# A change to a kernel

A Trainium2 kernel in raw Bass for eight cores. Each change is traced through the code before it is run; then its result is given, and at the end why.

## The inputs

From the reference program:

~~~python
D_MODEL = 1024
BATCH = 8
SEQ = 2048
DEPTH = 1
DEC_BATCH = 128
DEC_SEQ = 1
MIX_WIDTH = 2 * D_MODEL
CONV_CH = MIX_WIDTH // 2
CONV_GROUPS = 16
SHORT_CONV_W = 3
SSM_CH = MIX_WIDTH - CONV_CH
SSM_HEAD_DIM = 64
SSM_HEADS = SSM_CH // SSM_HEAD_DIM
SSM_GROUPS = 2
SSM_STATE = 128
SSM_CONV_W = 4
SSM_CHUNK = 128
XBC_CH = SSM_CH + 2 * SSM_GROUPS * SSM_STATE
IN_COLS = 3 * CONV_CH + SSM_CH + XBC_CH + SSM_HEADS
D_FF = 4 * D_MODEL
ALPHA = (2 * DEPTH) ** 0.25
BETA = (8 * DEPTH) ** -0.25
LN_EPS = 1e-5
RMS_EPS = 1e-5
def setup_inputs(seed: int = 0) -> dict:
    key = jax.random.key(seed)
    ks = jax.random.split(key, 32)
    f32 = jnp.float32
    nrm = lambda k, shape, s: jax.random.normal(k, shape, f32) * s
    dt0 = jnp.exp(jax.random.uniform(ks[20], (DEPTH, SSM_HEADS), f32, np.log(1e-3), np.log(1e-1)))
    return {
        'x_prompt': nrm(ks[0], (BATCH, SEQ, D_MODEL), 1.0),
        'x_sample': nrm(ks[1], (DEC_BATCH, DEC_SEQ, D_MODEL), 1.0),
        'state_conv': nrm(ks[2], (DEPTH, DEC_BATCH, SHORT_CONV_W - 1, CONV_CH), 1.0),
        'state_ssm_conv': nrm(ks[3], (DEPTH, DEC_BATCH, SSM_CONV_W - 1, XBC_CH), 1.0),
        'state_ssm': nrm(ks[4], (DEPTH, DEC_BATCH, SSM_HEADS, SSM_HEAD_DIM, SSM_STATE), 0.1),
        'c_prompt': nrm(ks[5], (BATCH, D_MODEL), 1.0),
        'c_sample': nrm(ks[6], (DEC_BATCH, D_MODEL), 1.0),
        'w_ada': nrm(ks[7], (DEPTH, D_MODEL, 6 * D_MODEL), 0.1 * D_MODEL ** -0.5),
        'b_ada': nrm(ks[8], (DEPTH, 6 * D_MODEL), 0.01),
        'w_in': nrm(ks[9], (DEPTH, D_MODEL, IN_COLS), D_MODEL ** -0.5),
        'conv_w': nrm(ks[10], (DEPTH, SHORT_CONV_W, CONV_CH), SHORT_CONV_W ** -0.5),
        'conv_norm_w': 1.0 + nrm(ks[11], (DEPTH, CONV_CH), 0.02),
        'ssm_conv_w': nrm(ks[12], (DEPTH, SSM_CONV_W, XBC_CH), SSM_CONV_W ** -0.5),
        'ssm_conv_b': nrm(ks[13], (DEPTH, XBC_CH), 0.01),
        'dt_bias': dt0 + jnp.log(-jnp.expm1(-dt0)),
        'a_log': jnp.log(jax.random.uniform(ks[14], (DEPTH, SSM_HEADS), f32, 1.0, 16.0)),
        'd_skip': 1.0 + nrm(ks[15], (DEPTH, SSM_HEADS), 0.02),
        'ssm_norm_w': 1.0 + nrm(ks[16], (DEPTH, SSM_CH), 0.02),
        'w_out': nrm(ks[17], (DEPTH, MIX_WIDTH, D_MODEL), BETA * MIX_WIDTH ** -0.5),
        'ln1_g': 1.0 + nrm(ks[18], (DEPTH, D_MODEL), 0.02),
        'ln1_b': nrm(ks[19], (DEPTH, D_MODEL), 0.01),
        'w_up': nrm(ks[21], (DEPTH, D_MODEL, D_FF), D_MODEL ** -0.5),
        'w_down': nrm(ks[22], (DEPTH, D_FF, D_MODEL), BETA * D_FF ** -0.5),
        'ln2_g': 1.0 + nrm(ks[23], (DEPTH, D_MODEL), 0.02),
        'ln2_b': nrm(ks[24], (DEPTH, D_MODEL), 0.01),
    }
~~~

## The kernel

This version passes the check below. Parts that the changes do not touch are left out, as marked.

~~~python
import numpy as np
from contextlib import ExitStack
import concourse.bass as bass
import concourse.mybir as mybir
from concourse.bass_utils import run_bass_kernel_spmd
F32 = mybir.dt.float32
BF16 = mybir.dt.bfloat16
AF = mybir.ActivationFunctionType
ALU = mybir.AluOpType
AX = mybir.AxisListType
T = 2048
NS = 16
NTOK = T + NS
# ... lines 14 to 16 left out
NSLOT = 5
TILES = [(0, 512), (512, 512), (1024, 512), (1536, 512), (2048, 16)]
ORDER1 = [(0, 512), (512, 512), (1024, 512), (2048, 16), (1536, 512)]
ORDER2 = [(2048, 16), (0, 512), (512, 512), (1024, 512), (1536, 256), (1792, 256)]
V_BADA, V_CW, V_CNW, V_SCW, V_SCB = 0, 48, 72, 80, 128
V_L1G, V_L1B, V_L2G, V_L2B = 140, 148, 156, 164
V_DCH, V_ALCH, V_DTBCH, V_SNWCH = 172, 180, 188, 196
V_ALB, V_DTB, V_DSB = 204, 220, 236
NV = 252
C_ID, C_MLE, C_MGT, C_BONES, C_ONES, C_SEL = 0, 128, 256, 384, 512, 640
NC_ = 656
MASKED = -1e30
def bc(ap, shape):
    return ap.broadcast_to(shape)
def mm(pe, out, pairs):
    last = None
    for i, (l, m) in enumerate(pairs):
        last = pe.matmul(out, lhsT=l, rhs=m, start=(i == 0), stop=(i == len(pairs) - 1))
    return last
def heads(ap):
    return ap.rearrange("p (h x) -> p h x", x=64)
def build_program():
    nc = bass.Bass("TRN2", target_bir_lowering=False)
    din = lambda n, sh: nc.dram_tensor(n, sh, F32, kind="ExternalInput").ap()
    dout = lambda n, sh: nc.dram_tensor(n, sh, F32, kind="ExternalOutput").ap()
    xT_d = din("xT", [4, 128, 4096])
    xsT_d = din("xsT", [1024, NS])
    cT_d = din("cT", [1024, 17])
# ... lines 45 to 51 stand in the diff
    yT_d = dout("yT", [4, 128, 4096])
    ysT_d = dout("ysT", [1024, NS])
    ncp_d = dout("ncp", [128, 16])
    nscp_d = dout("nscp", [128, 36])
    nsp_d = dout("nsp", [128, 1024])
    ncs_d = dout("ncs", [128, 8 * NS * 2])
    nscs_d = dout("nscs", [128, 12 * NS * 3])
    nss_d = dout("nss", [NS, 128, 1024])
    with ExitStack() as es:
        sem = lambda n: es.enter_context(nc.semaphore(n))
        sb = lambda n, sh, dt=F32: es.enter_context(nc.sbuf_tensor("s_" + n, sh, dt))
        R1 = sb("R1", [128, 16 * NTOK], BF16)
# ... lines 64 to 66 left out
        vecs = sb("vecs", [128, NV])
        cst = sb("cst", [128, NC_])
        mod = sb("mod", [128, 48, 17])
        cTf = sb("cTf", [128, 8, 17])
        cTb = sb("cTb", [128, 8, 17], BF16)
        xs = sb("xs", [128, 8, NS])
        identb = sb("identb", [128, 128], BF16)
        bonesb = sb("bonesb", [128, 128], BF16)
        onesb = sb("onesb", [128, 128], BF16)
        DI = sb("DI", [128, 8, 128], BF16)
        maskb = sb("maskb", [128, 4, 128], BF16)
        dtb = sb("dtb", [128, 5, 256])
        zsS = sb("zsS", [128, 8, NS])
        aneg = sb("aneg", [128, 16])
        anegch = sb("anegch", [128, 8])
        wdt = sb("wdt", [128, 8, 16], BF16)
# ... lines 83 to 85 left out
        nscp_sb = sb("nscp_sb", [128, 12, 3])
        stc = sb("stc", [128, 8, NS, 2])
        stsc = sb("stsc", [128, 12, NS, 3])
        ncs_sb = sb("ncs_sb", [128, 8, NS, 2])
        nscs_sb = sb("nscs_sb", [128, 12, NS, 3])
# ... lines 91 to 98 stand in the diff
        R1f = R1.bitcast(F32)
        Ub32 = U.bitcast(F32)
        r2f = lambda off, n: R2[:, off:off + n]
        r2b = lambda off, n: R2b[:, 2 * off:2 * off + n]
        ident = cst[:, C_ID:C_ID + 128]
        mle = cst[:, C_MLE:C_MLE + 128]
        mgt = cst[:, C_MGT:C_MGT + 128]
        ones = cst[:, C_ONES:C_ONES + 128]
        blocks = []
# ... lines 108 to 122 stand in the diff
        for cb, h in ((1, 1), (2, 0), (2, 1), (3, 0), (3, 1)):
            B_OUT[cb, h] = addblk(D_OUT + 2 * cb + h)
        B_UP, B_DN = [], []
        for q in range(4):
            B_UP.append([addblk(D_MLP + 8 * q + i) for i in range(4)])
            B_DN.append([addblk(D_MLP + 8 * q + 4 + i) for i in range(4)])
        late_before = [8 + sum(LATE_ADA[:n]) for n in range(7)]
        late_end = [8] + [B_XBC[n + 1] for n in range(5)]
        d_vecs, d_cst, d_cT, d_xs, d_stc, d_stsc, d_wdt = (sem("d_" + n) for n in ("vecs", "cst", "cT", "xs", "stc", "stsc", "wdt"))
        d_w = [sem(f"d_w{i}") for i in range(NSLOT)]
        d_xin = [sem(f"d_xin{i}") for i in range(4)]
        d_st = [sem(f"d_st{i}") for i in range(4)]
        d_nss = [sem(f"d_nss{i}") for i in range(4)]
        d_out = sem("d_out")
        d_wo = [sem(f"d_wo{i}") for i in range(3)]
# ... lines 138 to 145 stand in the diff
        a_xt, a_btok, a_E, a_L, a_sbf, a_th, a_sq, a_rs = (sem(n) for n in ("a_xt", "a_btok", "a_E", "a_L", "a_sbf", "a_th", "a_sq", "a_rs"))
        v_xd, v_m, v_sadd, v_z, v_gate, v_fin, v_s0 = (sem(n) for n in ("v_xd", "v_m", "v_sadd", "v_z", "v_gate", "v_fin", "v_s0"))
        l_xw, l_ce, l_dec = sem("l_xw"), sem("l_ce"), sem("l_dec")
        sm_dve, sm_act, p_sT, v_rj, p_bcj, l_sd, v_st, p_zs, zs_ok, p_sn = (sem(n) for n in ("sm_dve", "sm_act", "p_sT", "v_rj", "p_bcj", "l_sd", "v_st", "p_zs", "zs_ok", "p_sn"))
        p_g, p_h, p_b, p_q, a_gcs, a_cB, a_sqc, a_rsc, v_pf, v_cA, v_gb, v_ymc, v_cz, l_ncp, l_ncs = (
            sem(n) for n in ("p_g", "p_h", "p_b", "p_q", "a_gcs", "a_cB", "a_sqc", "a_rsc", "v_pf", "v_cA", "v_gb", "v_ymc", "v_cz", "l_ncp", "l_ncs"))
        mm_o, v_xs, v_dns = (sem(n) for n in ("mm_o", "v_xs", "v_dns"))
        LN = [dict((n, sem(f"{n}{j}")) for n in ("v_x", "a_lsq", "p_mean", "p_msq", "v_stat", "a_rstd", "v_ln", "l_ln", "a_ln", "v_sv")) for j in range(2)]
        mm_up, a_rl, v_h, mm_dn, v_res = sem("mm_up"), sem("a_rl"), sem("v_h"), sem("mm_dn"), sem("v_res")
# ... lines 155 to 162 stand in the diff
        Btok = [R1[:, 5120 + i * 256:5376 + i * 256] for i in range(2)]
        A3 = R1[:, 5632:6400].rearrange("p (c x) -> p c x", x=48)
        acs3 = R1[0:48, 6400:8448]
        sqp = R1[:, 8448:10496].rearrange("p (k t) -> p k t", t=256)
        Lq = [R1f[:, 5248 + i * 512:5760 + i * 512].rearrange("p (h s) -> p h s", s=128) for i in range(2)]
        Eq = [R1f[:, 6272 + i * 512:6784 + i * 512].rearrange("p (h s) -> p h s", s=128) for i in range(2)]
        th = R1f[:, 7296:7808].rearrange("p (k t) -> p k t", t=256)
        zs = [r2f(4096 + i * 2048, 2048).rearrange("p (k t) -> p k t", t=256) for i in range(2)]
        sel = r2b(8192, 2048)[0:48, :].rearrange("p (h s) -> p h s", s=128)
        nsel = r2b(9216, 2048)[0:48, :].rearrange("p (h s) -> p h s", s=128)
        Mh = [r2b(10240 + i * 1024, 2048).rearrange("p (h s) -> p h s", s=128) for i in range(2)]
        CE = [r2b(12288 + i * 1024, 2048).rearrange("p (h s) -> p h s", s=128) for i in range(2)]
# ... lines 175 to 181 stand in the diff
        sqs = r2b(1024, 128).rearrange("p (k j) -> p k j", j=NS)
        BCtok = r2f(1088, 512)
        rhsj = [r2f(1600 + i * 512, 512) for i in range(2)]
        T1s = r2f(2624, 1024)
        Stb = [r2f(3648 + i * 1024, 1024).rearrange("p (k n) -> p k n", n=128) for i in range(4)]
        pful = [r2f(i * 2052, 2050) for i in range(2)]
        gcs = [r2f(4104 + i * 512, 512) for i in range(2)]
        cA = [r2f(5128 + i * 512, 512) for i in range(3)]
        cB = [r2f(6664 + i * 512, 512) for i in range(2)]
        gbcv = [r2f(7688 + i * 512, 512) for i in range(3)]
        sqb = [r2b(9224 + i * 256, 512) for i in range(3)]
        rsq = [r2f(9992 + i * 512, 512) for i in range(2)]
# ... lines 194 to 204 left out
        Vv = R1[:, 0:8 * NTOK].rearrange("p (k t) -> p k t", t=NTOK)
        HQ = R1[:, 8 * NTOK:16 * NTOK].rearrange("p (k t) -> p k t", t=NTOK)
        ysTr = ysT_d.rearrange("(k p) t -> p k t", p=128)
        iters = [(kb, cc, i) for kb in range(4) for cc in range(2) for i in range(5)]
        NI = len(iters)
        taps_before = [sum(2 if i < 4 else 3 for (_, _, i) in iters[:s]) for s in range(NI + 1)]
        full_before = [sum(1 for (_, _, i) in iters[:s] if i < 4) for s in range(NI + 1)]
        used_up = {}
# ... lines 213 to 221 stand in the diff
            for b, s in zip(B_CONV[kb], (p_g, p_h, p_b)):
                used_up[b] = (s, 10 * (kb + 1))
        for (cb, h), b in B_OUT.items():
            used_up[b] = (mm_o, 32 + 2 * (cb + 1))
        for q in range(4):
            for n in range(4):
                used_up[B_UP[q][n]] = (mm_up, 40 * q + 10 * (n + 1))
                used_up[B_DN[q][n]] = (mm_dn, 40 * q + 10 * (n + 1))
# ... lines 230 to 241 left out
        loaded = lambda b: (d_w[b % NSLOT], 16 * (b // NSLOT + 1))
        wslot = lambda b: ring[b % NSLOT]
        col = lambda b, kk, cc: wslot(b)[:, kk, cc * 128:(cc + 1) * 128]
        def load_blocks(pool, b0, b1):
            for b in range(b0, b1):
                if b >= NSLOT:
                    pool.wait_ge(*used_up[b - NSLOT])
                pool.dma_start(out=wslot(b)[:, :, :], in_=blocks[b]).then_inc(d_w[b % NSLOT], 16)
        def pe_program(pe):
            def modulation(blk0, blk1):
                for c in range(2 * blk0, 2 * blk1):
# ... lines 253 to 259 stand in the diff
            modulation(0, 8)
            for kx in range(12):
# ... lines 262 to 311 stand in the diff
                for j in range(4):
                    last = pe.matmul(pb[2][:, j * 128:(j + 1) * 128], lhsT=sel[:, 4 * q + j, :], rhs=acs3[:, c * 128:(c + 1) * 128], start=True, stop=True)
                last.then_inc(p_row, 1)
            def segs(c, q):
                if 4 * c + q >= 1:
                    pe.wait_ge(a_L, 4 * c + q)
                pe.matmul(pb[3][:, :], lhsT=identb[:], rhs=maskb[:], start=True, stop=False)
                pe.matmul(pb[3][:, :], lhsT=acs3[:, c * 128:(c + 1) * 128], rhs=nsel[:, 4 * q:4 * q + 4, :], start=False, stop=False)
                for j in range(4):
                    last = pe.matmul(pb[3][:, j * 128:(j + 1) * 128], lhsT=sel[:, 4 * q + j, :], rhs=acs3[:, c * 128:(c + 1) * 128], start=False, stop=(j == 3))
                last.then_inc(p_seg, 1)
            def gate_proj(c, u):
# ... lines 324 to 330 left out
                for cc in range(2):
                    last = mm(pe, pb[7][:, cc * 256:(cc + 1) * 256], [(col(B_Z[ku], kk, cc), Uv[:, kk, (c // 2) * 256:(c // 2 + 1) * 256]) for kk in range(8)])
# ... lines 333 to 338 left out
            def out_heads(m, g):
# ... lines 340 to 344 left out
                for kx in range(4 * g, 4 * g + 4):
                    cs = slice((kx % 4) * 128, (kx % 4 + 1) * 128)
                    pe.matmul(pb[4 + g][:, cs], lhsT=DI[:, kx, :], rhs=ymix[:, 8 + kx, m * 128:(m + 1) * 128], start=True, stop=False)
                    for h2 in range(2):
                        h = 2 * kx + h2
                        hs, ps = slice(h * 64, (h + 1) * 64), slice(h2 * 64, (h2 + 1) * 64)
                        pe.matmul(pb[4 + g][ps, cs], lhsT=xdt[m % 2][:, hs], rhs=Mh[m % 2][:, h, :], start=False, stop=False)
                        last = pe.matmul(pb[4 + g][ps, cs], lhsT=Sbf[:, hs], rhs=CE[m % 2][:, h, :], start=False, stop=True)
                last.then_inc(p_y, 1)
            for c in range(18):
                m = c - 1
                if c < 16:
# ... lines 357 to 359 left out
                    for kx in range(8):
                        last = pe.transpose(out=pbb[0][:, kx * 128:(kx + 1) * 128], in_=ymix[:, 8 + kx, ts_], identity=identb[:])
# ... lines 362 to 364 left out
                    for g in range(2):
                        last = pe.transpose(out=pbb[1][:, 512 + g * 128:512 + (g + 1) * 128], in_=BCT[:, g, ts_], identity=identb[:])
# ... lines 367 to 369 left out
                    for g in range(2):
                        last = pe.matmul(pb[1][:, g * 128:(g + 1) * 128], lhsT=BCT[:, g, ts_], rhs=BCT[:, 2 + g, ts_], start=True, stop=True)
# ... lines 372 to 381 left out
                if c >= 3 and c % 2 == 1:
# ... lines 383 to 386 left out
                    for g in range(2):
                        last = mm(pe, pb[7][:, g * 256:(g + 1) * 256], [(onesb[:], sqp[:, 4 * g + kk, :]) for kk in range(4)])
# ... lines 389 to 393 left out
                if c == 16:
                    pe.wait_ge(v_z, 32)
                    for k in range(8):
                        last = mm(pe, pb[7][:, k * 16:(k + 1) * 16], [(col(B_Z[k // 2], kk, k % 2), Uv[:, kk, T:NTOK]) for kk in range(8)])
                    last.then_inc(p_zs, 1)
                if 1 <= c <= 16:
                    state(m, 1)
                    out_heads(m, 1)
# ... lines 402 to 408 stand in the diff
            last.then_inc(p_sT, 1)
            for j in range(NS):
                pe.wait_ge(v_rj, j + 1)
                if j >= 7:
                    pe.wait_ge(v_st, 4 * (j - 7) + 3)
                mm(pe, pb[1 + j % 7][:, :], [(ones[0:16, :], rhsj[j % 2][0:16, :])]).then_inc(p_bcj, 1)
            pe.wait_ge(sm_act, 7)
            pe.wait_ge(v_st, 4 * NS)
            for g in range(2):
                last = mm(pe, pb[1][:, g * 16:(g + 1) * 16], [(onesb[:], sqs[:, 4 * g + kk, :]) for kk in range(4)])
            last.then_inc(p_sn, 1)
# ... lines 420 to 501 left out
        def act_program(act):
            A = lambda out, in_, func=AF.Copy, **kw: act.activation(out=out, in_=in_, func=func, **kw)
            act.wait_ge(d_cT, 16)
            A(cTb[:], cTf[:]).then_inc(c_act, 1)
            act.wait_ge(d_cst, 16)
            A(identb[:], ident).then_inc(c_act, 1)
            A(bonesb[:], cst[:, C_BONES:C_BONES + 128]).then_inc(c_act, 1)
            A(onesb[:], ones).then_inc(c_act, 1)
            act.wait_ge(d_vecs, 16)
            A(aneg[:], vecs[:, V_ALB:V_ALB + 16], AF.Exp).then_inc(c_act, 1)
            A(anegch[:], vecs[:, V_ALCH:V_ALCH + 8], AF.Exp).then_inc(c_act, 1)
            act.wait_ge(modv, 2)
            for i in range(4):
# ... lines 515 to 564 stand in the diff
                if Q >= 2:
                    act.wait_ge(l_ce, Q - 1)
                A(Eq[q % 2], pb[2][:, :].rearrange("p (h s) -> p h s", s=128), AF.Exp).then_inc(a_E, 1)
            def exp_segs(c, q):
# ... lines 569 to 572 left out
                A(Lq[q % 2], pb[3][:, :].rearrange("p (h s) -> p h s", s=128), AF.Exp).then_inc(a_L, 1)
# ... lines 574 to 719 left out
            def ln2_out(p, kk):
                t0, n = ORDER2[p]
                act.wait_ge(LN[1]["l_ln"], 8 * p + kk + 1)
                A(X1(kk, t0, n), lt1[(8 * p + kk) % 4][:, 0:n], AF.Identity, scale=vecs[:, V_L2G + kk:V_L2G + kk + 1],
                  bias=vecs[:, V_L2B + kk:V_L2B + kk + 1]).then_inc(LN[1]["a_ln"], 1)
# ... lines 725 to 734 left out
        def dve_program(dve):
            def tt(out, in0, in1, op):
                return dve.tensor_tensor(out=out, in0=in0, in1=in1, op=op)
            def ts(out, in0, s1, s2=None, op0=ALU.mult, op1=None):
                if op1 is None:
                    return dve.tensor_scalar(out=out, in0=in0, scalar1=s1, scalar2=None, op0=op0)
                return dve.tensor_scalar(out=out, in0=in0, scalar1=s1, scalar2=s2, op0=op0, op1=op1)
            def stt(out, in0, s, in1, op0=ALU.mult, op1=ALU.add):
                return dve.scalar_tensor_tensor(out=out, in0=in0, scalar=s, in1=in1, op0=op0, op1=op1)
            dve.wait_ge(d_cst, 16)
            dve.wait_ge(d_vecs, 16)
            for kx in range(8):
                last = ts(DI[:, kx, :], ident, vecs[:, V_DCH + kx:V_DCH + kx + 1])
            last.then_inc(c_dve, 1)
            ts(maskb[:], bc(cst[:, C_MGT:C_MGT + 128].unsqueeze(1), [128, 4, 128]), MASKED).then_inc(c_dve, 1)
# ... lines 750 to 759 stand in the diff
            dve.wait_ge(modv, 2)
            for i in range(4):
                dve.wait_ge(d_xin[i], 16)
                for kk in range(1, 8, 2):
                    ts(Uv[:, kk, i * 512:(i + 1) * 512], xin[i][:, kk, :], mod[:, 8 + kk, 0:1], mod[:, kk, 0:1], ALU.mult, ALU.add).then_inc(u_dve, 1)
                if i == 0:
                    dve.wait_ge(d_xs, 16)
# ... lines 767 to 798 stand in the diff
            ts(mod[:, 32:40, :], mod[:, 32:40, :], 1.0, op0=ALU.add).then_inc(modv, 1)
            ts(mod[:, 16:24, :], mod[:, 16:24, :], 1.0, 1.0 / ALPHA, op0=ALU.add, op1=ALU.mult).then_inc(modv, 1)
            ts(mod[:, 40:48, :], mod[:, 40:48, :], 1.0, 1.0 / ALPHA, op0=ALU.add, op1=ALU.mult).then_inc(modv, 1)
            dve.wait_ge(modv, 7)
            tt(A2[:], vecs[:, V_L1G:V_L1G + 8], mod[:, 32:40, 0], ALU.mult).then_inc(modv, 1)
# ... lines 804 to 839 stand in the diff
                for kx in range(kx0, kx0 + 4):
                    stt(ymix[:, 8 + kx, P * 256:(P + 1) * 256], zs[P % 2][:, kx, :], vecs[:, V_SNWCH + kx:V_SNWCH + kx + 1], rstdp[:, kx // 4, :],
                        ALU.mult, ALU.mult).then_inc(v_fin, 1)
            def gate_silu(c, u):
# ... lines 844 to 848 left out
                stt(zs[(c // 2) % 2][:, 2 * ku:2 * ku + 2, :], th, 1.0, pb[7][:, :].rearrange("p (k t) -> p k t", t=256), ALU.add, ALU.mult).then_inc(v_z, 1)
# ... lines 850 to 1082 left out
            dve.wait_ge(LN[1]["v_stat"], 24)
            for kk in range(8):
                ln_scale(LN[1], 5, kk, ORDER2, freed2)
        def pool_program(pool):
            load_blocks(pool, 0, 5)
# ... lines 1088 to 1101 stand in the diff
            pool.wait_ge(ac_dve, 3)
            for c in range(17):
                m = c - 1
                if c >= 1:
                    if m >= 1:
                        pool.wait_ge(a_sbf, 2 * m)
                    pool.tensor_tensor(out=heads(Sst), in0=heads(Sst), in1=bc(dec[:, m * 16:(m + 1) * 16].unsqueeze(2), [128, 16, 64]), op=ALU.mult).then_inc(l_dec, 1)
                if c < 16:
# ... lines 1110 to 1112 left out
                    pool.tensor_tensor(out=heads(xdtw[c % 2]), in0=heads(xTb), in1=bc(wst[:, c * 16:(c + 1) * 16].unsqueeze(2), [128, 16, 64]), op=ALU.mult).then_inc(l_xw, 1)
# ... lines 1114 to 1152 left out
        def sp_program(sp):
            k3 = lambda ap: ap.rearrange("(k p) c -> p k c", p=128)
            tile_kt = lambda d, i: d[i].rearrange("p (k t) -> p k t", t=512)
            sp.dma_start(out=vecs[:], in_=vecs_d).then_inc(d_vecs, 16)
            sp.dma_start(out=cst[:], in_=cst_d).then_inc(d_cst, 16)
            sp.dma_start(out=cTf[:], in_=k3(cT_d)).then_inc(d_cT, 16)
            sp.dma_start(out=xs[:], in_=k3(xsT_d)).then_inc(d_xs, 16)
            sp.dma_start(out=stc[:].rearrange("p a b c -> p (a b c)"), in_=stc_d).then_inc(d_stc, 16)
            sp.dma_start(out=stsc[:].rearrange("p a b c -> p (a b c)"), in_=stsc_d).then_inc(d_stsc, 16)
            for i in range(4):
# ... lines 1163 to 1170 stand in the diff
            sp.dma_start(out=nsp_d, in_=Sst).then_inc(d_out, 16)
            sp.wait_ge(d_out, 48)
            sp.wait_ge(v_fin, 64)
            sp.wait_ge(p_y, 32)
            for j in range(NS):
                if j >= 4:
                    sp.wait_ge(v_st, 4 * (j - 4) + 4)
                    sp.wait_ge(d_nss[j % 4], 16 * (j // 4))
                sp.dma_start(out=Stb[j % 4], in_=sts_d[j].rearrange("p (k n) -> p k n", n=128)).then_inc(d_st[j % 4], 16)
            sp.wait_ge(l_ncp, 8)
            sp.wait_ge(l_ncs, 8)
# ... lines 1182 to 1209 left out
def _blocks(w):
    n = w.shape[1] // 256
    return w.reshape(8, 128, n, 256).transpose(2, 1, 0, 3).reshape(n, 128, 2048)
_CACHE = {}
def kernel(x_prompt, x_sample, state_conv, state_ssm_conv, state_ssm, c_prompt, c_sample,
# ... lines 1215 to 1219 left out
    w_ada, w_in, w_out, w_up, w_down = f(w_ada)[0], f(w_in)[0], f(w_out)[0], f(w_up)[0], f(w_down)[0]
# ... lines 1221 to 1223 left out
    vecs = np.zeros((128, NV), np.float32)
    vecs[:, V_BADA:V_BADA + 48] = _fm(b_ada, 48)
    for tap in range(3):
        vecs[:, V_CW + tap * 8:V_CW + tap * 8 + 8] = _fm(conv_w[tap], 8)
    vecs[:, V_CNW:V_CNW + 8] = _fm(conv_norm_w, 8)
    for tap in range(4):
# ... lines 1230 to 1240 left out
    vecs[:, V_DTB:V_DTB + 16] = dt_bias[None, :]
    vecs[:, V_DSB:V_DSB + 16] = d_skip[None, :]
    consts = np.zeros((128, NC_), np.float32)
    idx = np.arange(128)
    consts[:, C_ID:C_ID + 128] = np.eye(128, dtype=np.float32)
    consts[:, C_MLE:C_MLE + 128] = (idx[:, None] <= idx[None, :])
    consts[:, C_MGT:C_MGT + 128] = (idx[:, None] > idx[None, :])
    consts[:, C_BONES:C_BONES + 128] = ((idx[:, None] // 64) == (idx[None, :] // 64))
    consts[:, C_ONES:C_ONES + 128] = 1.0
# ... lines 1250 to 1256 stand in the diff
        seq += [up_b[q * 4:q * 4 + 4], dn_b[q]]
    wblk = np.ascontiguousarray(np.concatenate(seq, axis=0))
    wdt = np.ascontiguousarray(w_in[:, 5632:5648].reshape(8, 128, 16).transpose(1, 0, 2).reshape(128, 128))
    tiles = lambda xT: np.ascontiguousarray(xT.reshape(8, 128, 4, 512).transpose(2, 1, 0, 3).reshape(4, 128, 4096))
    in_maps = []
    for b in range(8):
        js = slice(16 * b, 16 * b + 16)
        stc = state_conv[0, js]
        stsc = state_ssm_conv[0, js]
        in_maps.append({
            "xT": tiles(x_prompt[b].T),
# ... lines 1268 to 1289 left out
~~~

## The check

Each version is built for the chip and then run in the instruction-level simulator with its race detector on. The run must end, and the outputs must be finite and agree with the reference within bounds. A version can fail by a data race, a semaphore race, a deadlock, NaN or inf, wrong values, a read of memory that it has not written, or a refusal by the build. The simulator fills memory that was never written with NaN and refuses most reads of bytes that still belong to an earlier tile.

## Change 1, to the kernel above

~~~diff
--- before.py
+++ after.py
@@ -45,7 +45,7 @@
     stc_d = din("stc", [128, 8 * NS * 2])
     stsc_d = din("stsc", [128, 12 * NS * 3])
     sts_d = din("sts", [NS, 128, 1024])
-    wblk_d = din("wblk", [90, 128, 2048])
+    wblk_d = din("wblk", [86, 128, 2048])
     wdt_d = din("wdt", [128, 128])
     vecs_d = din("vecs", [128, NV])
     cst_d = din("consts", [128, NC_])
@@ -91,8 +91,10 @@
         xcs = sb("xcs", [128, 12, NS])
         dts = sb("dts", [128, 8, NS])
         small = sb("small", [128, 64])
-        pb = [es.enter_context(nc.psum_tensor(f"pb{i}", [128, 512], F32)) for i in range(8)]
-        pbb = [p.bitcast(BF16) for p in pb]
+        psum = es.enter_context(nc.psum_tensor("pb", [128, 4096], F32))
+        psumb = psum.bitcast(BF16)
+        pb = [psum[:, i * 512:(i + 1) * 512] for i in range(8)]
+        pbb = [psumb[:, i * 1024:(i + 1) * 1024] for i in range(8)]
         ymix = R1[:, :].rearrange("p (k t) -> p k t", t=NTOK)
         Uv = U[:, :].rearrange("p (k t) -> p k t", t=NTOK)
         R2b = R2.bitcast(BF16)
@@ -108,15 +110,14 @@
         def addblk(d):
             blocks.append(wblk_d[d].rearrange("p (k c) -> p k c", c=256))
             return len(blocks) - 1
-        D_ADA, D_XBC, D_DTX, D_Z, D_CONV, D_OUT, D_MLP = 0, 24, 30, 34, 38, 50, 58
-        LATE_ADA = [3, 3, 3, 3, 2, 2]
+        D_ADA, D_XBC, D_Z, D_CONV, D_OUT, D_MLP = 0, 24, 30, 34, 46, 54
+        LATE_ADA = [0, 0, 4, 4, 4, 4]
         B_ADA = [addblk(D_ADA + c) for c in range(8)]
         B_XBC = []
         for n in range(6):
             B_XBC.append(addblk(D_XBC + n))
             for _ in range(LATE_ADA[n]):
                 B_ADA.append(addblk(D_ADA + len(B_ADA)))
-        B_DTX = [addblk(D_DTX + c) for c in range(4)]
         B_Z = [addblk(D_Z + c) for c in range(4)]
         B_CONV = [[addblk(D_CONV + 3 * kb + g) for g in range(3)] for kb in range(4)]
         B_OUT = {}
@@ -138,8 +139,8 @@
         d_x = [sem(f"d_x{i}") for i in range(7)]
         c_act, c_dve = sem("c_act"), sem("c_dve")
         mm_ada, modv, u_act, u_dve, us_ok = sem("mm_ada"), sem("modv"), sem("u_act"), sem("u_dve"), sem("us_ok")
-        mm_x, pre_z, pre_ok, c0_ok, tap, silu, xsc, cs_ok, xcs_ok, pl_x, mm_dt, dts_ok = (
-            sem(n) for n in ("mm_x", "pre_z", "pre_ok", "c0_ok", "tap", "silu", "xsc", "cs_ok", "xcs_ok", "pl_x", "mm_dt", "dts_ok"))
+        mm_x, mm_xs, ac0, a_tail, tap, halo, silu, xsc, cs_ok, xcs_ok, l_ns, mm_dt, dts_ok = (
+            sem(n) for n in ("mm_x", "mm_xs", "ac0", "a_tail", "tap", "halo", "silu", "xsc", "cs_ok", "xcs_ok", "l_ns", "mm_dt", "dts_ok"))
         p_dt, sp_dve, sp_act, p_cum, ac_act, ac_dve, v_a3, p_a3, a_a3 = (
             sem(n) for n in ("p_dt", "sp_dve", "sp_act", "p_cum", "ac_act", "ac_dve", "v_a3", "p_a3", "a_a3"))
         p_xT, p_bT, p_cb, p_row, p_seg, p_y, p_st, p_z, p_ss = (sem(n) for n in ("p_xT", "p_bT", "p_cb", "p_row", "p_seg", "p_y", "p_st", "p_z", "p_ss"))
@@ -155,8 +156,12 @@
         xin = [x.rearrange("p (k t) -> p k t", t=512) for x in (R1f[:, 0:4096], R1f[:, 4096:8192], r2f(12320, 4096), R1f[:, 12352:16448])]
         ustmp = xcs[:, 0:8, :]
         BCT = r2b(0, 4 * T).rearrange("p (k t) -> p k t", t=T)
-        pre = [r2f(4096 + i * 2064, 2051) for i in range(2)]
-        ctmp = [[r2f(8224 + (i * 2 + j) * 512, 512) for j in range(2)] for i in range(4)]
+        xps = [psum[:, i * 1024:(i + 1) * 1024] for i in range(3)]
+        xac = [r2f(4096 + i * 1024, 1024) for i in range(3)]
+        cs1, cs2 = (r2f(7680 + i * 192, 192).rearrange("p (k j) -> p k j", j=NS) for i in range(2))
+        E16 = r2f(10240, 1024)[0:16, :].rearrange("p (h x) -> p h x", x=64)
+        dtr = r2f(11264, 16)[0:16, :]
+        late_ada = lambda c: pb[6][:, (c - 16) * 17:(c - 15) * 17] if c < 46 else pb[7][:, 192 + (c - 46) * 17:209 + (c - 46) * 17]
         xdt = [R1[:, i * 1024:(i + 1) * 1024] for i in range(2)]
         xTb = R1[:, 2048:3072]
         xdtw = [R1[:, 3072 + i * 1024:4096 + i * 1024] for i in range(2)]
@@ -175,7 +180,7 @@
         Sst, Sbf = r2f(14336, 1024), r2b(15360, 1024)
         rstdp = r2f(15872, 512).rearrange("p (g t) -> p g t", t=256)
         dtall, dta, acs, dec, wst = (dtb[:, i, :] for i in range(5))
-        spt = [r2f(4096 + i * 256, 256) for i in range(2)]
+        spt = [r2f(7168 + i * 256, 256) for i in range(2)]
         ch3 = lambda off: r2f(off, 128).rearrange("p (k j) -> p k j", j=NS)
         dtch, dAch, xdts, ysm, gs = (ch3(i * 128) for i in range(5))
         t1s, t2s = r2f(768, 128), r2f(896, 128)
@@ -213,9 +218,7 @@
         for n, b in enumerate(B_ADA):
             used_up[b] = (mm_ada, n + 1)
         for n, b in enumerate(B_XBC):
-            used_up[b] = (mm_x, 10 * (n + 1))
-        for n, b in enumerate(B_DTX):
-            used_up[b] = (mm_dt, n + 1)
+            used_up[b] = (mm_xs, 2 * (n + 1))
         for n, b in enumerate(B_Z):
             used_up[b] = (p_zs, 1)
         for kb in range(4):
@@ -253,7 +256,8 @@
                     b, cc = B_ADA[c // 2], c % 2
                     if cc == 0:
                         pe.wait_ge(*loaded(b))
-                    last = mm(pe, pb[5 + c // 16][:, (c % 16) * 32:(c % 16) * 32 + 17], [(col(b, kk, cc), cTb[:, kk, :]) for kk in range(8)])
+                    out = pb[5][:, c * 32:c * 32 + 17] if c < 16 else late_ada(c)
+                    last = mm(pe, out, [(col(b, kk, cc), cTb[:, kk, :]) for kk in range(8)])
                     if cc == 1:
                         last.then_inc(mm_ada, 1)
             pe.wait_ge(c_act, 1)
@@ -262,50 +266,50 @@
                 b, cc = B_XBC[kx // 2], kx % 2
                 if cc == 0:
                     pe.wait_ge(*loaded(b))
-                for i, (t0, n) in enumerate(TILES):
-                    g = kx * 5 + i
-                    if kx == 0:
-                        if i < 4:
+                for h in range(2):
+                    hh = 2 * kx + h
+                    if hh >= 3:
+                        pe.wait_ge(tap, 3 * (hh - 2))
+                        pe.wait_ge(a_tail, hh - 2)
+                    for i in (2 * h, 2 * h + 1):
+                        if kx == 0:
                             pe.wait_ge(u_act, 4 * (i + 1))
                             pe.wait_ge(u_dve, 4 * (i + 1))
-                        else:
-                            pe.wait_ge(us_ok, 2)
-                    if g >= 5:
-                        ko, io = divmod(g - 5, 5)
-                        if io < 4:
-                            pe.wait_ge(tap, 3 * (ko * 4 + io) + 3)
-                        else:
-                            pe.wait_ge(xsc, ko + 1)
-                    mm(pe, pb[g % 5][:, 0:n], [(col(b, kk, cc), Uv[:, kk, t0:t0 + n]) for kk in range(8)]).then_inc(mm_x, 1)
-                if cc == 1:
+                        last = mm(pe, xps[hh % 3][:, (i % 2) * 512:(i % 2 + 1) * 512], [(col(b, kk, cc), Uv[:, kk, i * 512:(i + 1) * 512]) for kk in range(8)])
+                    last.then_inc(mm_x, 1)
+                if kx == 0:
+                    pe.wait_ge(us_ok, 2)
+                mm(pe, pb[7][:, kx * 16:(kx + 1) * 16], [(col(b, kk, cc), Uv[:, kk, T:NTOK]) for kk in range(8)]).then_inc(mm_xs, 1)
+                if kx == 0:
+                    pe.wait_ge(d_wdt, 16)
+                    for c in range(16):
+                        mm(pe, pb[6][:, c * 16:(c + 1) * 16], [(Uv[:, kk, c * 128:(c + 1) * 128], wdt[:, kk, :]) for kk in range(8)])
+                    mm(pe, pb[6][0:16, 256:272], [(wdt[:, kk, :], Uv[:, kk, T:NTOK]) for kk in range(8)]).then_inc(p_dt, 1)
+                if kx == 2:
+                    pe.wait_ge(ac_dve, 1)
+                    pe.wait_ge(dts_ok, 1)
+                    mm(pe, pb[6][:, 0:256], [(mle, dta)]).then_inc(p_cum, 1)
+                    mm(pe, pb[6][:, 256:512], [(ones, dta)]).then_inc(p_cum, 1)
+                if kx in (5, 6):
+                    n = kx - 5
+                    pe.wait_ge(v_a3, 5)
+                    if n == 1:
+                        pe.wait_ge(a_a3, 1)
+                    for c in range(8):
+                        last = pe.transpose(out=pbb[6][0:48, c * 128:(c + 1) * 128], in_=A3[:, n * 8 + c, :], identity=identb[:])
+                    last.then_inc(p_a3, 1)
+                if kx == 4:
+                    for k in range(8):
+                        last = pe.matmul(pb[7][:, 256 + k * 16:272 + k * 16], lhsT=E16[:, 2 * k:2 * k + 2, :], rhs=dtr, start=True, stop=True)
+                    last.then_inc(mm_dt, 1)
+                if cc == 1 and late_before[kx // 2 + 1] > late_before[kx // 2]:
+                    pe.wait_ge(a_a3, 2)
                     modulation(late_before[kx // 2], late_before[kx // 2 + 1])
-            pe.wait_ge(tap, 144)
-            pe.wait_ge(xsc, 12)
+            pe.wait_ge(ac_dve, 3)
+            pe.wait_ge(silu, 24)
+            pe.wait_ge(a_tail, 24)
+            pe.wait_ge(v_s0, 4)
             pe.wait_ge(modv, 4)
-            for k in range(8):
-                b, cc = B_DTX[k // 2], k % 2
-                if cc == 0:
-                    pe.wait_ge(*loaded(b))
-                last = mm(pe, pb[4][:, k * 16:(k + 1) * 16], [(col(b, kk, cc), Uv[:, kk, T:NTOK]) for kk in range(8)])
-                if cc == 1:
-                    last.then_inc(mm_dt, 1)
-            pe.wait_ge(d_wdt, 16)
-            for c in range(16):
-                last = mm(pe, pb[5][:, c * 16:(c + 1) * 16], [(Uv[:, kk, c * 128:(c + 1) * 128], wdt[:, kk, :]) for kk in range(8)])
-            last.then_inc(p_dt, 1)
-            pe.wait_ge(ac_dve, 1)
-            mm(pe, pb[6][:, 0:256], [(mle, dta)]).then_inc(p_cum, 1)
-            mm(pe, pb[7][:, 0:256], [(ones, dta)]).then_inc(p_cum, 1)
-            pe.wait_ge(v_a3, 5)
-            pe.wait_ge(dts_ok, 1)
-            for n in range(2):
-                for c in range(8):
-                    last = pe.transpose(out=pbb[3 + n][0:48, c * 128:(c + 1) * 128], in_=A3[:, n * 8 + c, :], identity=identb[:])
-                last.then_inc(p_a3, 1)
-            pe.wait_ge(ac_dve, 3)
-            pe.wait_ge(silu, 48)
-            pe.wait_ge(v_s0, 4)
-            pe.wait_ge(a_a3, 2)
             def rows(c, q):
                 if 4 * c + q >= 1:
                     pe.wait_ge(a_E, 4 * c + q)
@@ -402,7 +406,7 @@
                 if c < 16:
                     rows(c, 3)
                     segs(c, 3)
-            pe.wait_ge(xcs_ok, 12)
+            pe.wait_ge(xcs_ok, 1)
             pe.wait_ge(v_fin, 64)
             for k in range(4):
                 last = pe.transpose(out=pb[0][0:16, k * 128:(k + 1) * 128], in_=xcs[:, 8 + k, :], identity=ident)
@@ -515,50 +519,50 @@
                 act.wait_ge(d_xin[i], 16)
                 for kk in range(0, 8, 2):
                     A(Uv[:, kk, i * 512:(i + 1) * 512], xin[i][:, kk, :], AF.Identity, scale=mod[:, 8 + kk, 0:1], bias=mod[:, kk, 0:1]).then_inc(u_act, 1)
-            act.wait_ge(us_ok, 2)
-            act.wait_ge(pre_z, 2)
-            act.wait_ge(u_act, 16)
-            act.wait_ge(u_dve, 16)
-            silu_out = lambda m: ymix[:, 8 + m // 4, (m % 4) * 512:(m % 4 + 1) * 512] if m < 32 else BCT[:, m // 4 - 8, (m % 4) * 512:(m % 4 + 1) * 512]
-            def silu_of(m):
-                act.wait_ge(tap, 3 * m + 3)
-                A(silu_out(m), ctmp[m % 4][1], AF.Silu, bias=vecs[:, V_SCB + m // 4:V_SCB + m // 4 + 1]).then_inc(silu, 1)
-            for kx in range(12):
-                prb = pre[kx % 2]
-                for i in range(4):
-                    m, t0 = kx * 4 + i, i * 512
-                    act.wait_ge(mm_x, kx * 5 + i + 1)
-                    if kx >= 2:
-                        act.wait_ge(tap, 3 * ((kx - 2) * 4 + min(i + 1, 3)) + 3)
-                        act.wait_ge(pl_x, kx - 1)
-                    A(prb[:, 3 + t0:515 + t0], pb[i][:, :]).then_inc(pre_ok, 1)
-                    act.wait_ge(pre_ok, m + 1)
-                    if m >= 4:
-                        act.wait_ge(tap, 3 * (m - 4) + 3)
-                    A(ctmp[m % 4][0], prb[:, t0:t0 + 512], AF.Identity, scale=vecs[:, V_SCW + kx:V_SCW + kx + 1]).then_inc(c0_ok, 1)
-                    if i > 0:
-                        silu_of(m - 1)
-                silu_of(kx * 4 + 3)
-                act.wait_ge(mm_x, kx * 5 + 5)
-                A(nscs_sb[:, kx, :, 2], pb[4][:, 0:16]).then_inc(xsc, 1)
-                act.wait_ge(cs_ok, 4 * (kx + 1))
-                A(xcs[:, kx, :], small[:, 0:16], AF.Silu, bias=vecs[:, V_SCB + kx:V_SCB + kx + 1]).then_inc(xcs_ok, 1)
-            act.wait_ge(mm_dt, 4)
-            A(dts[:].rearrange("p a b -> p (a b)"), pb[4][:, 0:128]).then_inc(dts_ok, 1)
-            act.wait_ge(sp_dve, 1)
-            A(spt[1], spt[0], AF.Abs).then_inc(sp_act, 1)
-            act.wait_ge(sp_act, 1)
-            A(spt[1], spt[1], AF.Exp, scale=-1.0).then_inc(sp_act, 1)
-            act.wait_ge(sp_act, 2)
-            A(spt[1], spt[1], AF.Ln, bias=1.0).then_inc(sp_act, 1)
-            act.wait_ge(p_cum, 2)
-            A(acs, pb[6][:, 0:256]).then_inc(ac_act, 1)
-            A(dec, pb[7][:, 0:256], AF.Exp).then_inc(ac_act, 1)
-            act.wait_ge(ac_dve, 2)
-            A(wst, wst, AF.Exp, scale=-1.0).then_inc(ac_act, 1)
-            for n in range(2):
-                act.wait_ge(p_a3, n + 1)
-                A(acs3[:, n * 1024:(n + 1) * 1024], pbb[3 + n][0:48, 0:1024]).then_inc(a_a3, 1)
+            def silu_of(hh):
+                kx, h = divmod(hh, 2)
+                act.wait_ge(tap, 3 * hh + 3)
+                if h == 1:
+                    act.wait_ge(halo, 3 * kx + 3)
+                out = ymix[:, 8 + kx, h * 1024:(h + 1) * 1024] if kx < 8 else BCT[:, kx - 8, h * 1024:(h + 1) * 1024]
+                A(out, xac[hh % 3], AF.Silu, bias=vecs[:, V_SCB + kx:V_SCB + kx + 1]).then_inc(silu, 1)
+            for hh in range(24):
+                kx, h = divmod(hh, 2)
+                act.wait_ge(mm_x, hh + 1)
+                if hh >= 3:
+                    act.wait_ge(silu, hh - 2)
+                A(xac[hh % 3], xps[hh % 3], AF.Copy, scale=vecs[:, V_SCW + 36 + kx:V_SCW + 37 + kx]).then_inc(ac0, 1)
+                if h == 0 and kx >= 2:
+                    act.wait_ge(halo, 3 * (kx - 1))
+                A(small[:, (kx % 2) * 4:(kx % 2) * 4 + 3] if h == 0 else nscp_sb[:, kx, :], xps[hh % 3][:, 1021:1024]).then_inc(a_tail, 1)
+                if hh >= 1:
+                    silu_of(hh - 1)
+                if hh == 4:
+                    act.wait_ge(sp_dve, 1)
+                    A(spt[1], spt[0], AF.Abs).then_inc(sp_act, 1)
+                    act.wait_ge(sp_act, 1)
+                    A(spt[1], spt[1], AF.Exp, scale=-1.0).then_inc(sp_act, 1)
+                    act.wait_ge(sp_act, 2)
+                    A(spt[1], spt[1], AF.Ln, bias=1.0).then_inc(sp_act, 1)
+                if hh == 7:
+                    act.wait_ge(p_cum, 2)
+                    A(acs, pb[6][:, 0:256]).then_inc(ac_act, 1)
+                    A(dec, pb[6][:, 256:512], AF.Exp).then_inc(ac_act, 1)
+                if hh == 10:
+                    act.wait_ge(ac_dve, 2)
+                    A(wst, wst, AF.Exp, scale=-1.0).then_inc(ac_act, 1)
+                if hh in (13, 15):
+                    n = (hh - 13) // 2
+                    act.wait_ge(p_a3, n + 1)
+                    A(acs3[:, n * 1024:(n + 1) * 1024], pbb[6][0:48, 0:1024]).then_inc(a_a3, 1)
+            silu_of(23)
+            act.wait_ge(mm_xs, 12)
+            act.wait_ge(mm_ada, 24)
+            A(nscs_sb[:, :, :, 2], pb[7][:, 0:192].rearrange("p (k j) -> p k j", j=NS)).then_inc(xsc, 1)
+            act.wait_ge(mm_dt, 1)
+            A(dts[:].rearrange("p a b -> p (a b)"), pb[7][:, 256:384]).then_inc(dts_ok, 1)
+            act.wait_ge(cs_ok, 8)
+            A(xcs[:], cs1, AF.Silu).then_inc(xcs_ok, 1)
             def exp_rows(c, q):
                 Q = 4 * c + q
                 act.wait_ge(p_row, Q + 1)
@@ -750,10 +754,26 @@
             dve.wait_ge(c_act, 6)
             ts(aneg[:], aneg[:], -1.0).then_inc(c_dve, 1)
             ts(anegch[:], anegch[:], -1.0).then_inc(c_dve, 1)
+            for out, sign in ((sel, 1.0), (nsel, -1.0)):
+                ts(out, bc(cst[0:48, C_SEL:C_SEL + 16].unsqueeze(2), [48, 16, 128]), sign).then_inc(v_s0, 1)
+            ts(E16, bc(cst[0:16, C_ID:C_ID + 16].unsqueeze(2), [16, 16, 64]), 1.0).then_inc(c_dve, 1)
+            wb = lambda k: bc(vecs[:, V_SCW + k * 12:V_SCW + k * 12 + 12].unsqueeze(2), [128, 12, NS])
+            dve.wait_ge(d_stsc, 16)
+            tt(cs1, stsc[:, :, :, 0], wb(0), ALU.mult).then_inc(cs_ok, 1)
+            for k in (1, 2):
+                if k == 2:
+                    dve.wait_ge(cs_ok, 3)
+                tt(cs2, stsc[:, :, :, k], wb(k), ALU.mult).then_inc(cs_ok, 1)
+                dve.wait_ge(cs_ok, 2 * k)
+                tt(cs1, cs1, cs2, ALU.add).then_inc(cs_ok, 1)
+            dve.wait_ge(cs_ok, 5)
+            tt(cs1, cs1, bc(vecs[:, V_SCB:V_SCB + 12].unsqueeze(2), [128, 12, NS]), ALU.add).then_inc(cs_ok, 1)
             def mod_bias(grp):
-                dve.wait_ge(mm_ada, 8 * (grp + 1))
-                tt(mod[:, grp * 16:(grp + 1) * 16, :], pb[5 + grp][:, :].rearrange("p (c x) -> p c x", x=32)[:, :, 0:17],
-                   bc(vecs[:, V_BADA + grp * 16:V_BADA + (grp + 1) * 16].unsqueeze(2), [128, 16, 17]), ALU.add).then_inc(modv, 1)
+                dve.wait_ge(mm_ada, (8, 24, 24)[grp])
+                c0, c1 = (0, 16, 46, 48)[grp:grp + 2]
+                src = (pb[5][:, :].rearrange("p (c x) -> p c x", x=32)[:, :, 0:17], pb[6][:, 0:510].rearrange("p (c x) -> p c x", x=17),
+                       pb[7][:, 192:226].rearrange("p (c x) -> p c x", x=17))[grp]
+                tt(mod[:, c0:c1, :], src, bc(vecs[:, V_BADA + c0:V_BADA + c1].unsqueeze(2), [128, c1 - c0, 17]), ALU.add).then_inc(modv, 1)
             mod_bias(0)
             dve.wait_ge(modv, 1)
             ts(mod[:, 8:16, :], mod[:, 8:16, :], 1.0, op0=ALU.add).then_inc(modv, 1)
@@ -767,32 +787,55 @@
                     tt(ustmp, xs[:], mod[:, 8:16, 1:17], ALU.mult).then_inc(us_ok, 1)
                     dve.wait_ge(us_ok, 1)
                     tt(Uv[:, :, T:NTOK], ustmp, mod[:, 0:8, 1:17], ALU.add).then_inc(us_ok, 1)
-            for i in range(2):
-                dve.memset(pre[i][:, 0:3], 0.0).then_inc(pre_z, 1)
-            dve.wait_ge(d_stsc, 16)
-            for kx in range(12):
+            d3 = lambda ap: ap.rearrange("p (c h) -> p c h", h=16)
+            for hh in range(24):
+                kx, h = divmod(hh, 2)
                 w = lambda k: vecs[:, V_SCW + k * 12 + kx:V_SCW + k * 12 + kx + 1]
-                prb = pre[kx % 2]
-                for i in range(4):
-                    m, t0 = kx * 4 + i, i * 512
-                    c0, c1 = ctmp[m % 4]
-                    dve.wait_ge(c0_ok, m + 1)
-                    if m >= 4:
-                        dve.wait_ge(silu, m - 3)
-                    stt(c1, prb[:, t0 + 1:t0 + 513], w(1), c0).then_inc(tap, 1)
-                    dve.wait_ge(tap, 3 * m + 1)
-                    stt(c0, prb[:, t0 + 2:t0 + 514], w(2), c1).then_inc(tap, 1)
-                    dve.wait_ge(tap, 3 * m + 2)
-                    stt(c1, pb[i][:, :], w(3), c0).then_inc(tap, 1)
-                cs = small[:, 0:16]
-                if kx >= 1:
-                    dve.wait_ge(xcs_ok, kx)
-                ts(cs, stsc[:, kx, :, 0], w(0)).then_inc(cs_ok, 1)
-                for k in range(1, 4):
-                    dve.wait_ge(cs_ok, 4 * kx + k)
-                    if k == 3:
-                        dve.wait_ge(xsc, kx + 1)
-                    stt(cs, stsc[:, kx, :, k] if k < 3 else nscs_sb[:, kx, :, 2], w(k), cs).then_inc(cs_ok, 1)
+                ac, ps = xac[hh % 3], xps[hh % 3]
+                dve.wait_ge(a_tail, hh + 1)
+                for d in (1, 2, 3):
+                    if d > 1:
+                        dve.wait_ge(tap, 3 * hh + d - 1)
+                    stt(ac[:, d:1024], ps[:, 0:1024 - d], w(3 - d), ac[:, d:1024]).then_inc(tap, 1)
+                if h == 1:
+                    tail = small[:, (kx % 2) * 4:(kx % 2) * 4 + 3]
+                    dve.wait_ge(a_tail, hh)
+                    for d in (1, 2, 3):
+                        dve.wait_ge(*(tap, 3 * hh + 3) if d == 1 else (halo, 3 * kx + d - 1))
+                        stt(ac[:, 0:d], tail[:, 3 - d:3], w(3 - d), ac[:, 0:d]).then_inc(halo, 1)
+                if hh == 2:
+                    dve.wait_ge(p_dt, 1)
+                    tt(d3(spt[0]), d3(pb[6][:, 0:256]), bc(vecs[:, V_DTB:V_DTB + 16].unsqueeze(1), [128, 16, 16]), ALU.add).then_inc(sp_dve, 1)
+                    dve.tensor_copy(out=dtr, in_=pb[6][0:16, 256:272]).then_inc(dts_ok, 1)
+                if hh == 4:
+                    dve.wait_ge(sp_act, 3)
+                    ts(spt[0], spt[0], 0.0, op0=ALU.max).then_inc(sp_dve, 1)
+                    dve.wait_ge(sp_dve, 2)
+                    tt(dtall, spt[0], spt[1], ALU.add).then_inc(sp_dve, 1)
+                    dve.wait_ge(sp_dve, 3)
+                    dve.wait_ge(c_dve, 5)
+                    tt(d3(dta), d3(dtall), bc(aneg[:, :].unsqueeze(1), [128, 16, 16]), ALU.mult).then_inc(ac_dve, 1)
+                if hh == 8:
+                    dve.wait_ge(ac_act, 2)
+                    tt(wst, acs, pb[6][:, 256:512], ALU.subtract).then_inc(ac_dve, 1)
+                    r1, r2 = d3(spt[0]), d3(spt[1])
+                    dve.tensor_copy(out=A3[:, :, 0:16], in_=d3(acs)).then_inc(v_a3, 1)
+                    dve.wait_ge(v_a3, 1)
+                    tt(r1, d3(acs), A3[:, :, 0:16], ALU.subtract).then_inc(v_a3, 1)
+                    dve.wait_ge(v_a3, 2)
+                    dve.tensor_copy(out=A3[:, :, 16:32], in_=r1).then_inc(v_a3, 1)
+                    dve.wait_ge(v_a3, 3)
+                    tt(r2, r1, A3[:, :, 16:32], ALU.subtract).then_inc(v_a3, 1)
+                    dve.wait_ge(v_a3, 4)
+                    dve.tensor_copy(out=A3[:, :, 32:48], in_=r2).then_inc(v_a3, 1)
+                if hh == 11:
+                    dve.wait_ge(ac_act, 3)
+                    tt(wst, wst, dtall, ALU.mult).then_inc(ac_dve, 1)
+            dve.wait_ge(xsc, 1)
+            tt(cs2, nscs_sb[:, :, :, 2], wb(3), ALU.mult).then_inc(cs_ok, 1)
+            dve.wait_ge(cs_ok, 7)
+            tt(cs1, cs1, cs2, ALU.add).then_inc(cs_ok, 1)
+            dve.wait_ge(dts_ok, 2)
             mod_bias(1)
             mod_bias(2)
             dve.wait_ge(modv, 4)
@@ -804,36 +847,6 @@
             tt(B2[:], vecs[:, V_L1B:V_L1B + 8], mod[:, 32:40, 0], ALU.mult).then_inc(modv, 1)
             dve.wait_ge(modv, 9)
             tt(B2[:], B2[:], mod[:, 24:32, 0], ALU.add).then_inc(modv, 1)
-            d3 = lambda ap: ap.rearrange("p (c h) -> p c h", h=16)
-            dve.wait_ge(p_dt, 1)
-            dve.wait_ge(silu, 48)
-            tt(d3(spt[0]), d3(pb[5][:, 0:256]), bc(vecs[:, V_DTB:V_DTB + 16].unsqueeze(1), [128, 16, 16]), ALU.add).then_inc(sp_dve, 1)
-            dve.wait_ge(sp_act, 3)
-            ts(spt[0], spt[0], 0.0, op0=ALU.max).then_inc(sp_dve, 1)
-            dve.wait_ge(sp_dve, 2)
-            tt(dtall, spt[0], spt[1], ALU.add).then_inc(sp_dve, 1)
-            dve.wait_ge(pl_x, 12)
-            dve.memset(Sst, 0.0).then_inc(v_s0, 1)
-            dve.memset(Sbf, 0.0).then_inc(v_s0, 1)
-            for out, sign in ((sel, 1.0), (nsel, -1.0)):
-                ts(out, bc(cst[0:48, C_SEL:C_SEL + 16].unsqueeze(2), [48, 16, 128]), sign).then_inc(v_s0, 1)
-            dve.wait_ge(sp_dve, 3)
-            dve.wait_ge(c_dve, 4)
-            tt(d3(dta), d3(dtall), bc(aneg[:, :].unsqueeze(1), [128, 16, 16]), ALU.mult).then_inc(ac_dve, 1)
-            dve.wait_ge(ac_act, 2)
-            tt(wst, acs, pb[7][:, 0:256], ALU.subtract).then_inc(ac_dve, 1)
-            r1, r2 = d3(spt[0]), d3(spt[1])
-            dve.tensor_copy(out=A3[:, :, 0:16], in_=d3(acs)).then_inc(v_a3, 1)
-            dve.wait_ge(v_a3, 1)
-            tt(r1, d3(acs), A3[:, :, 0:16], ALU.subtract).then_inc(v_a3, 1)
-            dve.wait_ge(v_a3, 2)
-            dve.tensor_copy(out=A3[:, :, 16:32], in_=r1).then_inc(v_a3, 1)
-            dve.wait_ge(v_a3, 3)
-            tt(r2, r1, A3[:, :, 16:32], ALU.subtract).then_inc(v_a3, 1)
-            dve.wait_ge(v_a3, 4)
-            dve.tensor_copy(out=A3[:, :, 32:48], in_=r2).then_inc(v_a3, 1)
-            dve.wait_ge(ac_act, 3)
-            tt(wst, wst, dtall, ALU.mult).then_inc(ac_dve, 1)
             dve.wait_ge(ac_dve, 3)
             def finish(P, kx0):
                 dve.wait_ge(a_rs, 2 * P + 2)
@@ -1088,14 +1101,12 @@
             pool.dma_start(out=wdt[:], in_=wdt_d.rearrange("p (k c) -> p k c", c=16)).then_inc(d_wdt, 16)
             load_blocks(pool, 5, B_XBC[0] + 1)
             pool.wait_ge(d_stsc, 16)
+            pool.tensor_copy(out=nscs_sb[:, :, :, 0:2], in_=stsc[:, :, :, 1:3]).then_inc(l_ns, 1)
+            pool.wait_ge(u_act, 12)
+            pool.wait_ge(u_dve, 12)
+            pool.memset(Sst, 0.0).then_inc(v_s0, 1)
+            pool.memset(Sbf, 0.0).then_inc(v_s0, 1)
             nxt = B_XBC[0] + 1
-            for kx in range(12):
-                lim = (B_XBC[kx // 2] if kx % 2 else late_end[kx // 2]) + NSLOT
-                load_blocks(pool, nxt, lim)
-                nxt = lim
-                pool.tensor_copy(out=nscs_sb[:, kx, :, 0:2], in_=stsc[:, kx, :, 1:3])
-                pool.wait_ge(pre_ok, kx * 4 + 4)
-                pool.tensor_copy(out=nscp_sb[:, kx, :], in_=pre[kx % 2][:, T:T + 3]).then_inc(pl_x, 1)
             load_blocks(pool, nxt, B_Z[3] + 1)
             nxt = B_Z[3] + 1
             pool.wait_ge(v_s0, 4)
@@ -1163,8 +1174,9 @@
                 if i > 0:
                     sp.wait_ge(*loaded(B_ADA[2 + i]))
                 sp.dma_start(out=xin[i], in_=tile_kt(xT_d, i)).then_inc(d_xin[i], 16)
-            sp.wait_ge(pl_x, 12)
-            sp.wait_ge(xsc, 12)
+            sp.wait_ge(a_tail, 24)
+            sp.wait_ge(xsc, 1)
+            sp.wait_ge(l_ns, 1)
             sp.dma_start(out=nscp_d, in_=nscp_sb[:].rearrange("p a b -> p (a b)")).then_inc(d_out, 16)
             sp.dma_start(out=nscs_d, in_=nscs_sb[:].rearrange("p a b c -> p (a b c)")).then_inc(d_out, 16)
             sp.wait_ge(v_sadd, 32)
@@ -1250,7 +1262,7 @@
     consts[0:48, C_SEL:C_SEL + 16] = np.tile(np.eye(16, dtype=np.float32), (3, 1))
     in_b, out_b = _blocks(w_in[:, 0:5632]), [_blocks(w_out[h * 1024:(h + 1) * 1024]) for h in range(2)]
     up_b, dn_b = _blocks(w_up), [_blocks(w_down[q * 1024:(q + 1) * 1024]) for q in range(4)]
-    seq = [_blocks(w_ada), in_b[16:22], _blocks(np.repeat(w_in[:, 5632:5648], 64, axis=1)), in_b[12:16]]
+    seq = [_blocks(w_ada), in_b[16:22], in_b[12:16]]
     seq += [in_b[g * 4 + kb][None] for kb in range(4) for g in (1, 2, 0)]
     seq += [out_b[h][cb][None] for cb in range(4) for h in range(2)]
     for q in range(4):
~~~

### Trace

1. Hunks in diff order.
- `wblk_d` shrinks from 90 to 86 blocks.
- PSUM becomes one [128, 4096] tensor, with `pb`/`pbb` as slices of it.
- The block table loses `D_DTX`/`B_DTX`, and `LATE_ADA` becomes `[0, 0, 4, 4, 4, 4]`.
- Semaphores: `mm_xs, ac0, a_tail, halo, l_ns` come in; `pre_z, pre_ok, c0_ok, pl_x` go.
- Buffers: `xps` (banks 0-1, 2-3, 4-5), `xac`, `cs1/cs2`, `E16`, `dtr` and `late_ada` are new, and `spt` moves.
- `used_up` for `B_XBC` now uses `mm_xs`.
- PE: late modulation goes to banks 6/7. The xBC loop works in half rows, with dt, cumsum, A3 transposes and dt expansion folded in at fixed `kx`.
- ACT and DVE: loops over 24 half rows carry the small dt work at fixed `hh`.
- Pool: `nscs_sb` is one copy, and `Sst`/`Sbf` memsets move here.
- SP waits follow the new names. The host drops the repeated dt columns.

2. Block count. The host gives 24 ada, 6 xBC, 4 z, 12 conv, 8 out and 32 MLP blocks: 24+6+4+12+8+32 = 86. The offsets 0, 24, 30, 34, 46, 54 match, and 54+32 = 86. `LATE_ADA` sums to 16, and with 8 early blocks that makes 24.

3. R2 layout, in fp32 words. `BCT` 0-4096, `xac` 4096-7168, `spt` 7168-7680, `cs1/cs2` 7680-8064, `sel` 8192-9216, `nsel` 9216-10240, `E16` 10240-11264, `dtr` 11264-11280. Could these meet `xin[2]` at 12320-16416? None reaches it. `Sst` at 14336 does lie inside, but the pool memsets follow `pool.wait_ge(u_act, 12)` and `pool.wait_ge(u_dve, 12)`, which count tiles 0-2 as consumed.

4. PSUM reuse by `xps`. At hh=2 the PE writes banks 4-5 without a `tap` wait, and bank 5 held the early modulation. `mod_bias(0)` read it before `modv`, which precedes `u_act`; at `kx == 0` the PE waits for `u_act` and `u_dve` up to 16. That orders the write after the read. At hh=3, `pe.wait_ge(tap, 3)` and `a_tail` 1 cover half row 0. At hh=11, `tap` 27 and `a_tail` 9 cover half row 8, the previous user of slot 2.

5. Conv arithmetic. ACT writes `xac` as w3·x. DVE adds `ps[:, 0:1024-d]` times w(3-d) into `ac[:, d:]`, which is the causal shift. For h=1 the three leading columns get the halo from `small`, filled by ACT at h=0 and guarded on reuse by `halo` 3*(kx-1). DVE waits `a_tail` hh+1 before touching the same banks, so ACT and DVE do not read one half row's bank together; the Trainium skill's PSUM page makes such simultaneous access a collision even for two reads.

6. First trips of the folded dt work. At kx=0 the PE produces `p_dt`. DVE at hh=2 writes `spt[0]` (`sp_dve` 1) and `dtr` (`dts_ok` 1). ACT at hh=4 waits `sp_dve` 1 and makes `sp_act` 3. DVE at hh=4 waits that, then `c_dve` 5 (DI, maskb, aneg, anegch, E16 are five increments), and sets `ac_dve` 1. The PE at kx=2 has already issued half rows 4 and 5 (`mm_x` 6), so both engines can reach hh=4. `p_cum` 2 follows, ACT at hh=7 sets `ac_act` 2, and DVE at hh=8 carries `v_a3` to 5. No cycle up to here.

7. Middle trip, kx=5 on the PE. Half rows 10 and 11 are issued, so `mm_x` reaches 12. Then `if kx in (5, 6)` gives n=0: `pe.wait_ge(v_a3, 5)` is reachable by step 6, since DVE hh=8 needs only earlier half rows. The eight transposes raise `p_a3` to 1. The `kx == 4` branch does not apply.

8. Still kx=5, cc=1, so the last condition is evaluated. `late_before = [8 + sum(LATE_ADA[:n]) for n in range(7)]` is [8, 8, 8, 12, 16, 20, 24]. With kx//2 = 2, `late_before[3] > late_before[2]` is 12 > 8: true. The PE therefore executes `pe.wait_ge(a_a3, 2)` before it starts kx=6.

9. Who can raise `a_a3` to 2? The printed increments are in ACT: `if hh in (13, 15)`, each after `act.wait_ge(p_a3, n + 1)`. The second needs `p_a3` 2, whose transposes are the PE's own n=1 branch at kx=6. The PE queue has its wait at kx=5 ahead of them.

10. Does ACT even reach hh=13? Its loop waits `mm_x` hh+1. With the PE stopped after `mm_x` 12, ACT completes hh=11 and stops at hh=12 on `act.wait_ge(mm_x, 13)`. So `a_a3` stays at 0, not even 1. DVE stops at hh=12 on `a_tail` 13. An unseen later increment in ACT could not help, as it would sit behind that stalled wait. The removed code waited for `a_a3` 2 only after both transposes, so the ordering is new here.

11. Could the condition have been false at kx=5 through late blocks starting one group later? `LATE_ADA[2] = 4` is attached to the third xBC block, which kx=4 and 5 use; at kx=1 and kx=3 the comparison is 8 > 8 and skips. The first true trip is kx=5.

12. Weight loading as an earlier stop. Block 10 (`B_XBC[2]`) reuses the slot of block 5, freed by `mm_ada` 6, long past. Blocks 8 and 9 are freed by `mm_xs` 2 and 4. The pool does not stop the PE before kx=5.

13. Other possible earlier faults. Bank 6 writes at kx=2 wait `ac_dve` 1 and `dts_ok` 1, after DVE's reads; those at kx=5 wait `v_a3` 5, which follows DVE's read of columns 256:512 and ACT's `ac_act` 2. `v_s0` is raised by two engines but its printed waits are for the full 4. DVE reads 1024 words across two banks; the skill's advanced page allows one instruction to read several PSUM banks. The skill does not say whether an ACT Copy may take a per-partition scale AP, so a build refusal stays a small doubt.

14. Forecast. The wait for `a_a3` 2 at kx=5 precedes, on the same queue, the kx=6 transposes that its second increment needs, with ACT also starved of `mm_x` 13. This holds on every schedule, and nothing earlier on the printed lines fails. The run should end in a deadlock.

Verdict before the run: it deadlocks (chance of passing: 2 in 100).

### Result

The version deadlocked.

~~~text
DeadlockException: Deadlock detected!
simulate(): machine quiescent with 5 timeline(s) still parked — deadlock:
  Core 0: ACT waits for PE, PE waits for ACT.
  Core 0: ACT is stuck at I-9168 (EventSemaphore, just before kernel.py:507): mm_x (Sem142) is 12 and must be >= 13. PE I-698 (Matmult, kernel.py:34) would add 1, but comes 87 instructions after I-611, where PE is stuck; 11 more instructions would add to it.
  Core 0: PE is stuck at I-611 (EventSemaphore, just before kernel.py:34): a_a3 (Sem163) is 0 and must be >= 2. ACT I-9183 (Activation, kernel.py:507) would add 1, but comes 15 instructions after I-9168, where ACT is stuck; 1 more instruction would add to it.
  Core 0: PL is stuck at I-14654 (EventSemaphore, just before kernel.py:252): mm_ada (Sem137) is 8 and must be >= 9. PE I-628 (Matmult, kernel.py:34) would add 1, but comes 17 instructions after I-611, where PE is stuck; 15 more instructions would add to it.
  Core 0: SP is stuck at I-15330 (EventSemaphore, just before kernel.py:1180): a_tail (Sem145) is 12 and must be >= 24. ACT I-9172 (Activation, kernel.py:507) would add 1, but comes 4 instructions after I-9168, where ACT is stuck; 11 more instructions would add to it.
  Core 0: DVE is stuck at I-11809 (EventSemaphore, just before kernel.py:747): a_tail (Sem145) is 12 and must be >= 13. ACT I-9172 (Activation, kernel.py:507) would add 1, but comes 4 instructions after I-9168, where ACT is stuck; 11 more instructions would add to it.
~~~

## Trying a fix

Steps 8 to 10 found it: PE parks at kx=5 on a_a3 (0, needs 2), ACT on mm_x (12, needs 13). LATE_ADA sets it off. The first late group must follow the kx=6 transposes; moving it keeps the bank 6 guard, which deletion would lose.

~~~diff
--- before.py
+++ after.py
@@ -112,5 +112,5 @@
             return len(blocks) - 1
         D_ADA, D_XBC, D_Z, D_CONV, D_OUT, D_MLP = 0, 24, 30, 34, 46, 54
-        LATE_ADA = [0, 0, 4, 4, 4, 4]
+        LATE_ADA = [0, 0, 0, 6, 5, 5]
         B_ADA = [addblk(D_ADA + c) for c in range(8)]
         B_XBC = []
~~~

late_before becomes [8, 8, 8, 8, 14, 19, 24], so the first wait for a_a3 2 comes at kx=7, after both transposes and mm_x 16, which carry ACT through hh=15. Block order on the host and ring stays consistent, and the sum stays 16. The remaining risk is a second fault behind the deadlock, in the half-row tail, the late bank 6 and 7 reads or left-out lines; the printed waits appear to cover those. Chance of passing: 85 in 100.

The patched version passed the check.

The pass confirms that both queues get past the wait, and that no printed or left-out line held a second fault that this check finds; the patched version was not run on a chip. The patch cures the fault: the guard on bank 6 stays and can now be met. It gives up one of the four places for late modulation, so the same 16 blocks go in three groups. No other printed place needs the same repair.

## Why change 1 failed

The deciding rule comes from the code: a queue executes its waits in order, so two queues deadlock when the increment that each waits for lies behind the other's wait. Before the change, PE waited for both copies only after it had issued both sets of transposes, and late modulation had banks 6 and 7 without that wait. A chip would hang too; the Trainium skill's page on hangs lists unsatisfiable semaphore waits as a cause (not run).

The trace in hindsight. Steps 8 to 10 decided it, and their arithmetic holds on a recount against the code and the message. One detail of step 13 is false: DVE reads `ps[:, 0:1024 - d]`, 1021 to 1023 words; it is ACT that reads all 1024. Nothing in the verdict rests on it.

The patched version keeps every other line, so it settles the doubt of step 13 for the build and the simulator: the `AF.Copy` with a per-partition scale was accepted, and so were DVE and ACT reads across two banks. The pass does not say what a chip does with these. Step 10's remark on an unseen ACT increment was a precaution; it is not needed, since the message counts the missing increments.

To carry over. When work is folded into another loop's iterations, and a table decides on which trip a wait first runs, compute that trip and check that the other engine can reach every increment it needs with the counts that the waiting queue has issued before it.
